# A change to a kernel

A Trainium2 kernel in Tile. Each change is traced through the code before it is run; then its result is given, and at the end why.

## The inputs

From the reference program:

~~~python
D_MODEL = 1024
BATCH = 1
SEQ = 512
DEPTH = 1
PLE_DIM = 256
BRANCH_WIDTH = 512
N_BRANCH = 3
SSM_WIDTH = BRANCH_WIDTH
SSM_GROUP = 16
SSM_GROUPS = SSM_WIDTH // SSM_GROUP
SSM_STATE = 64
DT_MIN = 1e-3
DT_MAX = 1e-1
CONV_WIDTH = BRANCH_WIDTH
CONV_TAPS = 3
HEAD_DIM = 64
N_Q_HEADS = BRANCH_WIDTH // HEAD_DIM
N_KV_HEADS = 2
GQA_GROUP = N_Q_HEADS // N_KV_HEADS
ATTN_WIDTH = N_Q_HEADS * HEAD_DIM
KV_WIDTH = N_KV_HEADS * HEAD_DIM
WINDOW = 128
BLOCK = WINDOW
ATTN_SCALE = 1.0 / math.sqrt(HEAD_DIM)
REL_BUCKETS = 32
REL_MAX_DIST = 128
FFN_HIDDEN = -(-8 * D_MODEL // (3 * 256)) * 256
RMS_EPS = 1e-6
IN_SIZES = (SSM_WIDTH, CONV_WIDTH, CONV_WIDTH, CONV_WIDTH, ATTN_WIDTH, KV_WIDTH, KV_WIDTH, N_BRANCH * D_MODEL)
IN_WIDTH = SSM_WIDTH + 3 * CONV_WIDTH + ATTN_WIDTH + 2 * KV_WIDTH + N_BRANCH * D_MODEL
kernel_name = "hybrid_s5_shortconv_swa_gated_trunk"
~~~

The reference program's inputs, by name, type and shape:

~~~text
x: float32 [1, 512, 1024]
p: float32 [1, 1, 512, 256]
rel_bias: float32 [32, 8]
norm_mix: float32 [1, 1024]
w_in: float32 [1, 1024, 5888]
ssm_lambda_re: float32 [1, 32, 64]
ssm_lambda_im: float32 [1, 32, 64]
ssm_b_re: float32 [1, 32, 64, 16]
ssm_b_im: float32 [1, 32, 64, 16]
ssm_c_re: float32 [1, 32, 16, 64]
ssm_c_im: float32 [1, 32, 16, 64]
ssm_d: float32 [1, 512]
ssm_log_dt: float32 [1, 32]
ssm_w_glu: float32 [1, 512, 512]
conv_w: float32 [1, 3, 512]
attn_sinks: float32 [1, 8]
w_branch: float32 [1, 3, 512, 1024]
w_out: float32 [1, 1024, 1024]
norm_ffn: float32 [1, 1024]
w_ffn_in: float32 [1, 1024, 5632]
w_ffn_out: float32 [1, 2816, 1024]
norm_ple: float32 [1, 1024]
w_ple_gate: float32 [1, 1024, 1024]
w_ple_proj: float32 [1, 256, 1024]
norm_final: float32 [1024]
~~~

## The kernel

This version passes the check below.

~~~python
import math
from collections import deque
from contextlib import ExitStack
import concourse.bass as bass
import concourse.tile as tile
from concourse import mybir
from concourse._compat import with_exitstack
F32 = mybir.dt.float32
F32R = mybir.dt.float32r
I32 = mybir.dt.int32
AF = mybir.ActivationFunctionType
ALU = mybir.AluOpType
PSUM = bass.MemoryType.PSUM
DRAM = bass.MemoryType.DRAM
T = 512
D = 1024
KD = D // 128
FFN = 2816
EPS = 1e-6
NEG = -1.0e30
MAGIC = 12582912.0
TWO_PI_DN = 6.28318500518798828125
INV_2PI = 1.0 / (2.0 * math.pi)
PI_C1 = 6.28125
PI_C2 = 0.0019350051879882812
PI_C3 = 2.0 * math.pi - PI_C1 - PI_C2
C_ID = 0
C_OH = 128
C_CI = 512
C_CM = 576
C_KI = 640
C_SG = 649
C_SP = 650
C_HP = 651
C_NH = 652
C_N = 656
def _const_table():
    import numpy as np
    c = np.zeros((128, C_N), np.float32)
    c[:, C_ID:C_ID + 128] = np.eye(128, dtype=np.float32)
    dist = np.arange(384) - 127
    ok = (dist >= 0) & (dist < 128)
    dc = np.clip(dist, 0, 127)
    df = np.maximum(dc, 1).astype(np.float32)
    large = 16 + (np.log(df / np.float32(16)) / np.float32(math.log(8.0)) * np.float32(16)).astype(np.int32)
    bucket = np.where(dc < 16, dc, np.minimum(large, 31))
    for e in range(384):
        if ok[e]:
            c[bucket[e], C_OH + e] = 1.0
        else:
            c[32, C_OH + e] = NEG
    c[:, C_CI:C_CI + 64] = np.arange(64, dtype=np.float32)
    c[:, C_CM:C_CM + 64] = 1.0
    c[:, C_CM] = 0.0
    c[:, C_KI:C_KI + 9] = 8.0 - np.arange(9, dtype=np.float32)
    c[:64, C_SG] = -1.0
    c[64:, C_SG] = 1.0
    c[:, C_SP] = c[:, C_SG] * np.float32(TWO_PI_DN)
    c[:, C_HP] = np.float32(math.pi / 2)
    c[:, C_NH] = -0.5
    return c
@with_exitstack
def hybrid_trunk_kernel(
    ctx: ExitStack,
    tc: tile.TileContext,
    x, p, rel_bias, norm_mix, w_in, lam_re, lam_im, b_re, b_im, c_re, c_im, ssm_d, log_dt,
    w_glu, conv_w, sinks, w_branch, w_out, norm_ffn, w_ffn_in, w_ffn_out, norm_ple,
    w_ple_gate, w_ple_proj, norm_final, cst_in, out,
):
    nc = tc.nc
    pe, act, dve, pool, sp = nc.tensor, nc.scalar, nc.vector, nc.gpsimd, nc.sync
    x2 = x[0]
    out2 = out[0]
    ctx.enter_context(tc.manual_schedule())
    def open_pool(stack, name, bufs=1, **kw):
        return stack.enter_context(tc.tile_pool(name=name, bufs=bufs, **kw))
    const = open_pool(ctx, "const")
    gainp = open_pool(ctx, "gain")
    rawp = open_pool(ctx, "raw", 2)
    hla = open_pool(ctx, "hla", 4)
    hpool = open_pool(ctx, "hT")
    sm = open_pool(ctx, "sm", 4)
    dram = open_pool(ctx, "dram", space=DRAM)
    psz = open_pool(ctx, "psz", 5, space=PSUM)
    pst = open_pool(ctx, "pst", 3, space=PSUM)
    def ps_z():
        return psz.tile([128, 512], F32, tag="z", name="z")
    def ps_t():
        return pst.tile([128, 512], F32, tag="t", name="t")
    cst = const.tile([128, C_N], F32, tag="cst", name="cst")
    ident = cst[:, C_ID:C_ID + 128]
    def ccol(i, n=1):
        return cst[:, i:i + n]
    halves = []
    slabs = []
    def add_slab(ap, k, n, axis):
        s = len(slabs)
        slabs.append(dict(ap=ap, k=k, n=n, raw=None))
        cnt = 2 if k * n == 2048 else 1
        for i in range(cnt):
            halves.append(dict(s=s, i=i, cnt=cnt, axis=axis, hl=None))
    def kn(ap):
        return ap.rearrange("(k p) n -> p k n", p=128)
    W_IN = w_in[0]
    add_slab(kn(w_ple_proj[0]), 2, 1024, "n")
    Z_ORDER = [0, 2, 20, 16, 18, 8, 12, 4, 10, 14, 6]
    for c in Z_ORDER:
        add_slab(kn(W_IN[:, c * 128:c * 128 + 256]), 8, 256, "n")
    def add_gate(r, pair):
        c0 = 2816 + r * 1024 + pair * 256
        add_slab(kn(W_IN[:, c0:c0 + 256]), 8, 256, "n")
    def add_branch(r, pair):
        add_slab(kn(w_branch[0, r][:, pair * 256:pair * 256 + 256]), 4, 256, "n")
    for r in (1, 2):
        for pair in range(4):
            add_gate(r, pair)
            add_branch(r, pair)
    add_gate(0, 0)
    add_slab(kn(w_glu[0]), 4, 512, "n")
    add_gate(0, 1)
    add_branch(0, 0)
    add_branch(0, 1)
    for pair in (2, 3):
        add_gate(0, pair)
        add_branch(0, pair)
    for n in range(2):
        for kk in range(2):
            add_slab(kn(w_out[0][kk * 512:kk * 512 + 512, n * 512:n * 512 + 512]), 4, 512, "k")
    CHUNKS = [(0, 8), (8, 8), (16, 6)]
    for h0, hn in CHUNKS:
        for j in range(h0, h0 + hn, 2):
            for ab in range(2):
                c0 = ab * FFN + j * 128
                add_slab(kn(w_ffn_in[0][:, c0:c0 + 256]), 8, 256, "n")
        for n in range(2):
            for k0 in range(0, hn, 4):
                kq = min(4, hn - k0)
                r0 = (h0 + k0) * 128
                add_slab(kn(w_ffn_out[0][r0:r0 + kq * 128, n * 512:n * 512 + 512]), kq, 512, "k")
    for n in range(2):
        for kk in range(2):
            add_slab(kn(w_ple_gate[0][kk * 512:kk * 512 + 512, n * 512:n * 512 + 512]), 4, 512, "k")
    state = dict(split=0, load=0, next=0, top=0, slot=0, pools=[hla] * 4)
    def emit_load():
        s = slabs[state["load"]]
        state["load"] += 1
        t = rawp.tile([128, 2048], F32, tag="raw", name="raw")
        v = t[:, 0:s["k"] * s["n"]].rearrange("p (k n) -> p k n", k=s["k"])
        sp.dma_start(out=v, in_=s["ap"])
        s["raw"] = v
    def emit_split():
        h = halves[state["split"]]
        state["split"] += 1
        while state["load"] <= h["s"]:
            emit_load()
        s = slabs[h["s"]]
        k, n, i = s["k"], s["n"], h["i"]
        if h["cnt"] == 1:
            src = s["raw"]
        elif h["axis"] == "n":
            n //= 2
            src = s["raw"][:, :, i * n:(i + 1) * n]
        else:
            k //= 2
            src = s["raw"][:, i * k:(i + 1) * k, :]
        pl = state["pools"][state["slot"] % len(state["pools"])]
        state["slot"] += 1
        hi = pl.tile([128, 1024], F32R, tag="hi", name="hi").rearrange("p (k n) -> p k n", k=k)
        lo = pl.tile([128, 1024], F32R, tag="lo", name="lo").rearrange("p (k n) -> p k n", k=k)
        act.copy(out=hi, in_=src)
        dve.tensor_tensor(lo, src, hi.bitcast(F32), ALU.subtract)
        h["hl"] = (hi, lo)
        nxt = h["s"] + 2
        while state["load"] < min(nxt, len(slabs)):
            emit_load()
    def ensure(h):
        while state["split"] <= min(h, len(halves) - 1):
            emit_split()
    def group(n):
        h = state["next"]
        state["next"] += n
        state["top"] = h + len(state["pools"]) - 1
        ensure(h + n - 1)
        return h
    def ahead(n=1):
        ensure(min(state["split"] + n - 1, state["top"]))
    def take():
        h = group(1)
        ensure(state["top"])
        return halves[h]["hl"]
    def take_n(n):
        h = group(n)
        return [halves[h + i]["hl"] for i in range(n)]
    def split_ap(src, hi, lo):
        act.copy(out=hi, in_=src)
        dve.tensor_tensor(lo, src, hi.bitcast(F32), ALU.subtract)
    def mm3(ps, wh, wl, ah, al, first, last):
        pe.matmul(ps, wh, ah, start=first, stop=False)
        pe.matmul(ps, wh, al, start=False, stop=False)
        pe.matmul(ps, wl, ah, start=False, stop=last)
    peq = deque()
    def pump():
        if peq:
            peq.popleft()()
        if len(peq) > 6:
            peq.popleft()()
    def flush():
        while peq:
            peq.popleft()()
    def gemm_T(ps, hl, m0, ah, al, kn_, t0=0, t1=T):
        hi, lo = hl
        for k in range(kn_):
            mm3(ps[:, t0:t1], hi[:, k, m0:m0 + 128], lo[:, k, m0:m0 + 128],
                ah[:, k, t0:t1], al[:, k, t0:t1], k == 0, k == kn_ - 1)
            pump()
    bg = []
    def step():
        flush()
        for g in list(bg):
            try:
                next(g)
            except StopIteration:
                bg.remove(g)
    def drain():
        while bg or peq:
            step()
    def rstd_of(xt, junk):
        ss = sm.tile([128, 1], F32, tag="ss", name="ss")
        act.activation(out=junk, in_=xt, func=AF.Square, accum_out=ss)
        ms = sm.tile([128, 1], F32, tag="ms", name="ms")
        dve.tensor_scalar(ms, ss, 1.0 / D, EPS, ALU.mult, ALU.add)
        rs = sm.tile([128, 1], F32, tag="rs", name="rs")
        pool.tensor_tensor(rs, ms, ccol(C_NH), ALU.pow)
        return rs
    def norm_a(np_, xt):
        xn = np_.tile([128, D], F32, tag="xn", name="xn")
        return xn, rstd_of(xt, xn)
    def norm_b(a, xt, gain):
        xn, rs = a
        dve.scalar_tensor_tensor(xn, xt, rs, gain, ALU.mult, ALU.mult)
        return xn
    def norm_pre(np_, xt, gain):
        return norm_b(norm_a(np_, xt), xt, gain)
    def norm_post(xn, dh, dl, t):
        for b in range(2):
            pt = ps_t()
            for k in range(4):
                pe.transpose(pt[:, k * 128:(k + 1) * 128], xn[:, (4 * b + k) * 128:(4 * b + k + 1) * 128], ident)
            v = pt.rearrange("p (k t) -> p k t", k=4)
            split_ap(v, dh[:, 4 * b:4 * b + 4, t * 128:(t + 1) * 128], dl[:, 4 * b:4 * b + 4, t * 128:(t + 1) * 128])
    def load_gain(v):
        g = gainp.tile([128, D], F32, tag="g", name="g")
        sp.dma_start(out=g, in_=v.partition_broadcast(128))
        return g
    def h_tiles():
        a = hpool.tile([128, KD, T], F32R, tag="h", name="h")
        b = hpool.tile([128, KD, T], F32R, tag="l", name="l")
        return a, b
    pp_d = dram.tile([T, D], F32, tag="pp", name="pp")
    su_d = dram.tile([512, 512], F32, tag="su", name="su")
    sy_d = dram.tile([512, 512], F32, tag="sy", name="sy")
    tb_d = dram.tile([128, 4 * 1536], F32, tag="tb", name="tb")
    bi_d = dram.tile([8, 384], F32, tag="bi", name="bi")
    pre = const.tile([128, 32, 9], F32, tag="pre", name="pre")
    pim = const.tile([128, 32, 9], F32, tag="pim", name="pim")
    mag8 = const.tile([128, 32], F32, tag="mag8", name="mag8")
    sink_b = const.tile([128, 8], F32, tag="sinkb", name="sink_b")
    vecs = const.tile([128, 16], F32, tag="vecs", name="vecs")
    ph1 = ExitStack()
    yp = open_pool(ph1, "yhl", 2, reuse_waits="tile")
    def y_tiles():
        a = yp.tile([128, 4, T], F32R, tag="yh", name="yh")
        b = yp.tile([128, 4, T], F32R, tag="yl", name="yl")
        return a, b
    st = ExitStack()
    stp = open_pool(st, "st", 2)
    pt_all = stp.tile([128, 4, 256], F32, tag="pin", name="pin", bufs=1)
    sp.dma_start(out=ident, in_=cst_in[:, C_ID:C_ID + 128])
    sp.dma_start(out=pt_all, in_=p[0, 0].rearrange("(t p) n -> p t n", p=128))
    emit_load()
    xts = []
    for t in range(4):
        xt = stp.tile([128, D], F32, tag="x", name="xt", bufs=3)
        sp.dma_start(out=xt, in_=x2[t * 128:(t + 1) * 128, :])
        xts.append(xt)
        if t == 0:
            sp.dma_start(out=cst[:, 128:C_N], in_=cst_in[:, 128:C_N])
            gain = load_gain(norm_mix[0])
    hTh, hTl = h_tiles()
    pTh = stp.tile([128, 2, T], F32R, tag="pth", name="pth", bufs=1)
    pTl = stp.tile([128, 2, T], F32R, tag="ptl", name="ptl", bufs=1)
    for k in range(2):
        pt = ps_t()
        for t in range(4):
            pe.transpose(pt[:, t * 128:(t + 1) * 128], pt_all[:, t, k * 128:(k + 1) * 128], ident)
        split_ap(pt, pTh[:, k], pTl[:, k])
    hl0, hl1 = take_n(2)
    xns = []
    n0 = {}
    def na(t):
        n0[t] = norm_a(stp, xts[t])
    def nb(t):
        xns.append(norm_b(n0[t], xts[t], gain))
    def pp_tile(t):
        po = stp.tile([128, D], F32, tag="po", name="po")
        for n, (wh, wl) in enumerate((hl0, hl1)):
            ps = ps_z()
            for k in range(2):
                a, b = pTh[:, k, t * 128:(t + 1) * 128], pTl[:, k, t * 128:(t + 1) * 128]
                pe.matmul(ps, a, wh[:, k], start=(k == 0), stop=False)
                pe.matmul(ps, a, wl[:, k], start=False, stop=False)
                pe.matmul(ps, b, wh[:, k], start=False, stop=(k == 1))
            if n == 0:
                act.copy(out=po[:, 0:512], in_=ps)
            else:
                dve.tensor_copy(po[:, 512:1024], ps)
        sp.dma_start(out=pp_d[t * 128:(t + 1) * 128, :], in_=po)
    def post0(t):
        norm_post(xns[t], hTh, hTl, t)
    na(0)
    na(1)
    nb(0)
    pp_tile(0)
    nb(1)
    ahead()
    pp_tile(1)
    na(2)
    nb(2)
    post0(0)
    pp_tile(2)
    na(3)
    nb(3)
    post0(1)
    pp_tile(3)
    ahead()
    def exp_small(tp, o, xin, shp):
        xc = tp.tile(shp, F32, tag="e_xc", name="e_xc")
        tt = tp.tile(shp, F32, tag="e_tt", name="e_tt")
        nn = tp.tile(shp, F32, tag="e_n", name="e_n")
        r = tp.tile(shp, F32, tag="e_r", name="e_r")
        q = tp.tile(shp, F32, tag="e_q", name="e_q")
        sh = tp.tile(shp, I32, tag="e_sh", name="e_sh")
        m = MAGIC + 127.0
        dve.tensor_scalar(xc, xin, -87.0, 88.0, ALU.max, ALU.min)
        dve.tensor_scalar(tt, xc, 1.4426950408889634, m, ALU.mult, ALU.add)
        dve.tensor_scalar(nn, tt, -m, None, ALU.add)
        dve.tensor_scalar(sh, tt.bitcast(I32), 23, None, ALU.logical_shift_left)
        dve.scalar_tensor_tensor(r, nn, -0.693359375, xc, ALU.mult, ALU.add)
        dve.scalar_tensor_tensor(r, nn, 2.12194440e-4, r, ALU.mult, ALU.add)
        dve.tensor_scalar(q, r, 1.0 / 5040.0, 1.0 / 720.0, ALU.mult, ALU.add)
        dve.tensor_tensor(q, q, r, ALU.mult)
        for c in (1.0 / 120.0, 1.0 / 24.0, 1.0 / 6.0, 0.5, 1.0):
            dve.scalar_tensor_tensor(q, q, c, r, ALU.add, ALU.mult)
        dve.scalar_tensor_tensor(o, q, 1.0, sh.bitcast(F32), ALU.add, ALU.mult)
    def turns(t, n):
        dve.tensor_scalar(n, t, MAGIC, -MAGIC, ALU.add, ALU.add)
        dve.tensor_tensor(t, t, n, ALU.subtract)
        dve.scalar_tensor_tensor(n, t, -1.0, t, ALU.mult, ALU.max)
    def prep_gen(tp):
        vr = tp.tile([16, 128], F32, tag="vr", name="vr")
        act.dma_start(out=vr[0:4], in_=ssm_d[0].rearrange("(a b) -> a b", b=128))
        act.dma_start(out=vr[4:16], in_=conv_w[0].rearrange("k (a b) -> (k a) b", b=128))
        rb = tp.tile([64, 8], F32, tag="rb", name="rb")
        dve.memset(rb[32:64], 1.0)
        act.dma_start(out=rb[0:32], in_=rel_bias)
        act.dma_start(out=sink_b, in_=sinks[0].partition_broadcast(128))
        lam = tp.tile([32, 2, 2, 64], F32, tag="lam", name="lam")
        for i, l in enumerate((lam_re, lam_im)):
            for j in range(2):
                act.dma_start(out=lam[:, i, j, :], in_=l[0])
        ldt = tp.tile([128, 32], F32, tag="ldt", name="ldt")
        act.dma_start(out=ldt, in_=log_dt[0].partition_broadcast(128))
        bt = tp.tile([32, 2, 1024], F32, tag="bt", name="bt")
        act.dma_start(out=bt[:, 0, :], in_=b_re[0].rearrange("g n p -> g (n p)"))
        act.dma_start(out=bt[:, 1, :], in_=b_im[0].rearrange("g n p -> g (n p)"))
        ctt = tp.tile([128, 4, 2, 64], F32, tag="ctt", name="ctt")
        act.dma_start(out=ctt[:, :, 0, :], in_=c_re[0].rearrange("(a g) p n -> (g p) a n", a=4))
        act.dma_start(out=ctt[:, :, 1, :], in_=c_im[0].rearrange("(a g) p n -> (g p) a n", a=4))
        yield
        ps = ps_t()
        pe.transpose(ps[:, 0:16], vr, ident[0:16, 0:16])
        dve.tensor_copy(vecs, ps[:, 0:16])
        ps = ps_t()
        pe.matmul(ps[0:8, 0:384], rb[0:33], cst[0:33, C_OH:C_OH + 384], start=True, stop=True)
        bo = tp.tile([8, 384], F32, tag="bo", name="bo")
        dve.tensor_copy(bo, ps[0:8, 0:384])
        sp.dma_start(out=bi_d, in_=bo)
        ps = ps_t()
        for i in range(2):
            pe.transpose(ps[:, i * 32:(i + 1) * 32], lam[:, i].rearrange("g j n -> g (j n)"), ident[0:32, 0:32])
        lt = tp.tile([128, 2, 32], F32, tag="lt", name="lt")
        dve.tensor_copy(lt, ps[:, 0:64].rearrange("p (i g) -> p i g", i=2))
        ps = ps_t()
        bv = bt.rearrange("g i (n q) -> g i n q", q=16)
        for q in range(16):
            pe.transpose(ps[:, q * 32:(q + 1) * 32], bv[:, :, :, q].rearrange("g i n -> g (i n)"), ident[0:32, 0:32])
        S3 = [128, 32, 16]
        T1 = tp.tile(S3, F32, tag="T1", name="T1")
        T2 = tp.tile(S3, F32, tag="T2", name="T2")
        psv = ps.rearrange("p (q g) -> p g q", q=16)
        act.copy(out=T1, in_=psv)
        act.copy(out=T2[0:64], in_=psv[64:128])
        act.copy(out=T2[64:128], in_=psv[0:64])
        tabs = tp.tile([128, 4, 512], F32, tag="tabs", name="tabs")
        ps = ps_t()
        for a in range(4):
            pe.transpose(ps[:, a * 128:(a + 1) * 128], ctt[:, a].rearrange("p i n -> p (i n)"), ident)
        act.copy(out=tabs[0:64, 2], in_=ps[0:64])
        act.mul(out=tabs[64:128, 2], in_=ps[64:128], mul=-1.0)
        act.mul(out=tabs[0:64, 3], in_=ps[64:128], mul=-1.0)
        act.mul(out=tabs[64:128, 3], in_=ps[0:64], mul=-1.0)
        yield
        LR, LI = lt[:, 0], lt[:, 1]
        S = [128, 32]
        def small(n):
            return tp.tile(S, F32, tag=n, name=n)
        dt, lr, mag, ang = small("dt"), small("lr"), small("mag"), small("ang")
        exp_small(tp, dt, ldt, S)
        dve.tensor_tensor(lr, LR, dt, ALU.mult)
        dve.tensor_tensor(ang, LI, dt, ALU.mult)
        exp_small(tp, mag, lr, S)
        n1, f1 = small("n1"), small("f1")
        dve.tensor_scalar(n1, ang, INV_2PI, MAGIC, ALU.mult, ALU.add)
        dve.tensor_scalar(n1, n1, -MAGIC, None, ALU.add)
        dve.scalar_tensor_tensor(f1, n1, -PI_C1, ang, ALU.mult, ALU.add)
        dve.scalar_tensor_tensor(f1, n1, -PI_C2, f1, ALU.mult, ALU.add)
        dve.scalar_tensor_tensor(f1, n1, -PI_C3, f1, ALU.mult, ALU.add)
        dve.tensor_scalar(f1, f1, INV_2PI, 0.5, ALU.mult, ALU.min)
        dve.tensor_scalar(f1, f1, -0.5, None, ALU.max)
        yield
        S9 = [128, 32, 9]
        tk = tp.tile(S9, F32, tag="tk", name="tk")
        nk = tp.tile(S9, F32, tag="nk", name="nk")
        mg = tp.tile(S9, F32, tag="mg", name="mg")
        dve.tensor_tensor(tk, f1.unsqueeze(2).to_broadcast(S9),
                          ccol(C_KI, 9).unsqueeze(1).to_broadcast(S9), ALU.mult)
        turns(tk, nk)
        act.activation(out=pim, in_=tk, func=AF.Sin, scale=TWO_PI_DN)
        act.activation(out=pre, in_=nk, func=AF.Sin, scale=-TWO_PI_DN, bias=ccol(C_HP))
        dve.memset(mg[:, :, 8:9], 1.0)
        dve.tensor_copy(mg[:, :, 7:8], mag.unsqueeze(2))
        dve.tensor_tensor(mg[:, :, 6:7], mg[:, :, 7:8], mg[:, :, 7:8], ALU.mult)
        dve.tensor_tensor(mg[:, :, 4:6], mg[:, :, 6:8], mg[:, :, 6:7].to_broadcast([128, 32, 2]), ALU.mult)
        dve.tensor_tensor(mg[:, :, 0:4], mg[:, :, 4:8], mg[:, :, 4:5].to_broadcast([128, 32, 4]), ALU.mult)
        dve.tensor_copy(mag8.unsqueeze(2), mg[:, :, 0:1])
        dve.tensor_tensor(pim, pim, mg, ALU.mult)
        dve.tensor_tensor(pre, pre, mg, ALU.mult)
        f8, n8 = small("f8"), small("n8")
        dve.tensor_scalar(f8, f1, 8.0, None, ALU.mult)
        dve.tensor_scalar(n8, f8, MAGIC, -MAGIC, ALU.add, ALU.add)
        dve.tensor_tensor(f8, f8, n8, ALU.subtract)
        yield
        SC = [128, 32, 64]
        th = tp.tile(SC, F32, tag="bt", name="th")
        nh = tp.tile(SC, F32, tag="nh", name="nh")
        dve.tensor_tensor(th, f8.unsqueeze(2).to_broadcast(SC), ccol(C_CI, 64).unsqueeze(1).to_broadcast(SC), ALU.mult)
        turns(th, nh)
        for tg, off, kw in ((th, 1024, dict(scale=ccol(C_SP))), (nh, 512, dict(scale=-TWO_PI_DN, bias=ccol(C_HP)))):
            for ct in range(4):
                v = tg[:, ct * 8:ct * 8 + 8].rearrange("p g c -> p (g c)")
                act.activation(out=v, in_=v, func=AF.Sin, **kw)
            sp.dma_start(out=tb_d.rearrange("p (a n) -> p a n", a=4)[:, :, off:off + 512],
                         in_=tg.rearrange("p (a g) c -> p a (g c)", a=4))
        yield
        den, nr, cr, ci, t1 = small("den"), small("nr"), small("cr"), small("ci"), small("t1")
        a_re, a_im = pre[:, :, 7], pim[:, :, 7]
        dve.tensor_tensor(den, LR, LR, ALU.mult)
        dve.tensor_tensor(t1, LI, LI, ALU.mult)
        dve.tensor_tensor(den, den, t1, ALU.add)
        dve.reciprocal(den, den)
        dve.tensor_scalar(nr, a_re, -1.0, None, ALU.add)
        dve.tensor_tensor(cr, nr, LR, ALU.mult)
        dve.tensor_tensor(t1, a_im, LI, ALU.mult)
        dve.tensor_tensor(cr, cr, t1, ALU.add)
        dve.tensor_tensor(cr, cr, den, ALU.mult)
        dve.tensor_tensor(ci, a_im, LR, ALU.mult)
        dve.tensor_tensor(t1, nr, LI, ALU.mult)
        dve.tensor_tensor(ci, ci, t1, ALU.subtract)
        dve.tensor_tensor(ci, ci, den, ALU.mult)
        scr, sci = small("scr"), small("sci")
        dve.tensor_scalar(scr, cr, ccol(C_SG), None, ALU.mult)
        dve.tensor_scalar(sci, ci, ccol(C_SG), None, ALU.mult)
        yield
        m1 = tp.tile(S3, F32, tag="m1", name="m1")
        def bc(a):
            return a.unsqueeze(2).to_broadcast(S3)
        bb = tabs[:, 0].rearrange("p (g q) -> p g q", q=16)
        bs = tabs[:, 1].rearrange("p (g q) -> p g q", q=16)
        dve.tensor_tensor(bb, T1, bc(cr), ALU.mult)
        dve.tensor_tensor(m1, T2, bc(sci), ALU.mult)
        dve.tensor_tensor(bb, bb, m1, ALU.add)
        m2 = tp.tile(S3, F32, tag="m1", name="m1")
        dve.tensor_tensor(bs, T2, bc(scr), ALU.mult)
        dve.tensor_tensor(m2, T1, bc(ci), ALU.mult)
        dve.tensor_tensor(bs, bs, m2, ALU.subtract)
        yield
        for ct in range(4):
            sp.dma_start(out=tb_d[:, ct * 1536:ct * 1536 + 512].rearrange("p (a n) -> p a n", a=4),
                         in_=tabs[:, :, ct * 128:(ct + 1) * 128])
        yield
    pr = ExitStack()
    prp = open_pool(pr, "prep", side="right")
    bg.append(prep_gen(prp))
    step()
    def z_tile():
        hl = take()
        ps = ps_z()
        gemm_T(ps, hl, 0, hTh, hTl, KD)
        return ps
    def u_out(n, ps):
        uP = prp.tile([128, 8, 64], F32, tag="uP", name="uP", bufs=2)
        act.copy(out=uP, in_=ps.rearrange("p (c j) -> p j c", j=8))
        sp.dma_start(out=su_d[n * 128:(n + 1) * 128, :], in_=uP.rearrange("p j c -> p (j c)"))
    hu = take_n(3)
    pu = [ps_z() for _ in range(3)]
    gemm_T(pu[0], hu[0], 0, hTh, hTl, KD, 0, 256)
    post0(2)
    gemm_T(pu[1], hu[1], 0, hTh, hTl, KD, 0, 256)
    post0(3)
    step()
    gemm_T(pu[2], hu[2], 0, hTh, hTl, KD, 0, 256)
    st.close()
    for n in range(3):
        gemm_T(pu[n], hu[n], 0, hTh, hTl, KD, 256, 512)
        u_out(n, pu[n])
    step()
    u_out(3, z_tile())
    step()
    at = ExitStack()
    ap_ = open_pool(at, "attn")
    KH = [ap_.tile([128, T], F32R, tag=f"KH{v}", name="KH") for v in range(2)]
    KL = [ap_.tile([128, T], F32R, tag=f"KL{v}", name="KL") for v in range(2)]
    ps = z_tile()
    for v in range(2):
        src = ps[64 * v:64 * v + 64]
        for o in (0, 64):
            act.copy(out=KH[v][o:o + 64], in_=src)
            dve.tensor_tensor(KL[v][o:o + 64], src, KH[v][o:o + 64].bitcast(F32), ALU.subtract)
    step()
    ps = z_tile()
    vT = ap_.tile([128, T], F32, tag="vT", name="vT")
    act.copy(out=vT, in_=ps)
    bias = ap_.tile([128, 8, 256], F32, tag="bias", name="bias")
    bsrc = bi_d[:, :]
    sp.dma_start(out=bias, in_=bass.AP(tensor=bsrc.tensor, offset=bsrc.offset, ap=[[1, 128], [384, 8], [1, 256]]))
    vh = ap_.tile([128, 4, 128], F32R, tag="vh", name="vh")
    vl = ap_.tile([128, 4, 128], F32R, tag="vl", name="vl")
    step()
    Q = []
    for c in range(4):
        ps = z_tile()
        if c == 0:
            pt = ps_t()
            for b in range(4):
                pe.transpose(pt[:, b * 128:(b + 1) * 128], vT[:, b * 128:(b + 1) * 128], ident)
            split_ap(pt.rearrange("p (b n) -> p b n", b=4), vh, vl)
        for o in range(2):
            q = ap_.tile([128, T], F32R, tag=f"Q{2 * c + o}", name="Q")
            src = ps[64 * o:64 * o + 64]
            hi = q[64 * o:64 * o + 64]
            act.mul(out=hi, in_=src, mul=0.125)
            dve.scalar_tensor_tensor(q[64 - 64 * o:128 - 64 * o], src, 0.125, hi.bitcast(F32), ALU.mult, ALU.subtract)
            Q.append(q)
        step()
    drain()
    pr.close()
    sfp = open_pool(at, "smax")
    cvp = open_pool(at, "conv")
    yah, yal = y_tiles()
    ych, ycl = y_tiles()
    class Unit:
        pass
    def qk_parts(u):
        kv, blk = u.kv, u.blk
        ks, kw, k0 = u.ks, u.kw, blk * 128 - (128 - u.ks)
        u.s = sfp.tile([128, 4, 256], F32, tag="s", name="s_t", bufs=4)
        u.mx = sm.tile([128, 4], F32, tag="mx", name="mx")
        def pair(pr_):
            pq = ps_t()
            for hh in range(2):
                q = Q[4 * kv + 2 * pr_ + hh][:, blk * 128:(blk + 1) * 128]
                o = pq[:, hh * 256:hh * 256 + kw]
                pe.matmul(o, q, KH[kv][:, k0:k0 + kw], start=True, stop=False)
                pe.matmul(o, q, KL[kv][:, k0:k0 + kw], start=False, stop=True)
            for hh in range(2):
                h = 2 * pr_ + hh
                brev = bias[:, 4 * kv + h, ::-1]
                dve.tensor_tensor_reduce(u.s[:, h, ks:256], pq[:, hh * 256:hh * 256 + kw], brev[:, ks:256],
                                         1.0, sink_b[:, 4 * kv + h:4 * kv + h + 1],
                                         ALU.add, ALU.max, u.mx[:, h:h + 1])
            if pr_ == 0:
                return
            nm = sm.tile([128, 4], F32, tag="nm", name="nm")
            dve.tensor_scalar(nm, u.mx, -1.0, None, ALU.mult)
            dn = sm.tile([128, 4], F32, tag="dn", name="dn")
            sx = sm.tile([128, 4], F32, tag="sx", name="sx")
            for h in range(4):
                act.activation(out=u.s[:, h, ks:256], in_=u.s[:, h, ks:256], func=AF.Exp,
                               bias=nm[:, h:h + 1], accum_out=dn[:, h:h + 1])
            dve.tensor_tensor(sx, nm, sink_b[:, 4 * kv:4 * kv + 4], ALU.add)
            act.activation(out=sx, in_=sx, func=AF.Exp)
            dve.tensor_tensor(dn, dn, sx, ALU.add)
            dve.reciprocal(dn, dn)
            for h in range(4):
                dve.tensor_scalar(u.s[:, h, ks:256], u.s[:, h, ks:256], dn[:, h:h + 1], None, ALU.mult)
        return [lambda: pair(0), lambda: pair(1)]
    def tr_parts(u):
        u.PT = []
        def one(half):
            pt = ps_t()
            for h in range(4):
                pe.transpose(pt[:, h * 128:(h + 1) * 128], u.s[:, h, half * 128:(half + 1) * 128], ident)
            Ph = sfp.tile([128, 512], F32R, tag=f"Ph{half}", name="Ph")
            Pl = sfp.tile([128, 512], F32R, tag=f"Pl{half}", name="Pl")
            split_ap(pt, Ph, Pl)
            u.PT.append((u.blk - 1 + half, Ph, Pl))
        return [lambda h=h: one(h) for h in range(u.ks // 128, 2)]
    def pv_parts(u):
        def go():
            kv, blk = u.kv, u.blk
            po = ps_t()
            for i, (kb, Ph, Pl) in enumerate(u.PT):
                wv = vh[:, kb, 64 * kv:64 * kv + 64]
                wl = vl[:, kb, 64 * kv:64 * kv + 64]
                mm3(po[0:64], wv, wl, Ph, Pl, i == 0, i == len(u.PT) - 1)
            pv = po[0:64].rearrange("p (a b t) -> p b a t", a=2, b=2)
            for o in range(2):
                dh = yah[64 * o:64 * o + 64, 2 * kv:2 * kv + 2, blk * 128:(blk + 1) * 128]
                dl = yal[64 * o:64 * o + 64, 2 * kv:2 * kv + 2, blk * 128:(blk + 1) * 128]
                split_ap(pv[:, o], dh, dl)
        return [go]
    units = []
    for blk in range(4):
        for kv in range(2):
            u = Unit()
            u.kv, u.blk, u.ks = kv, blk, (0 if blk else 128)
            u.kw = 256 - u.ks
            units.append(u)
    def attn_gen():
        n = len(units)
        for i in range(n + 4):
            if 0 <= i - 4:
                peq.extend(pv_parts(units[i - 4]))
            if 0 <= i - 3 < n:
                peq.extend(tr_parts(units[i - 3]))
            if i < n:
                peq.extend(qk_parts(units[i]))
            yield
    bg.append(attn_gen())
    step()
    for pair in range(2):
        cc, acc = [], []
        for i in range(2):
            ps = z_tile()
            c = cvp.tile([128, T], F32, tag="cc", name="cc", bufs=2)
            act.copy(out=c, in_=ps)
            cc.append(c)
            step()
        for i in range(2):
            ch = 2 * pair + i
            ps = z_tile()
            v = cvp.tile([128, T + 2], F32, tag="v", name="v")
            dve.memset(v[:, 0:2], 0.0)
            dve.tensor_tensor(v[:, 2:T + 2], ps, cc[i], ALU.mult)
            a = cvp.tile([128, T], F32, tag="acc", name="acc", bufs=2)
            def tap(k):
                return vecs[:, 4 + 4 * k + ch:5 + 4 * k + ch]
            dve.tensor_scalar(a, v[:, 0:T], tap(0), None, ALU.mult)
            dve.scalar_tensor_tensor(a, v[:, 1:T + 1], tap(1), a, ALU.mult, ALU.add)
            dve.scalar_tensor_tensor(a, v[:, 2:T + 2], tap(2), a, ALU.mult, ALU.add)
            acc.append(a)
            step()
        for i in range(2):
            ch = 2 * pair + i
            ps = z_tile()
            dve.tensor_tensor(acc[i], ps, acc[i], ALU.mult)
            split_ap(acc[i], ych[:, ch], ycl[:, ch])
            step()
    drain()
    at.close()
    mg_st = ExitStack()
    mp = open_pool(mg_st, "merge")
    merged = mp.tile([128, KD, T], F32, tag="merged", name="merged")
    sst = ExitStack()
    sgp = [open_pool(sst, "sg"), 2]
    sp_ = open_pool(sst, "ssm", 2)
    dbuf = sp_.tile([128, 8, 8, 16], F32, tag="D", name="dbuf", bufs=1)
    pool.memset(dbuf, 0.0)
    ybox = []
    SE = [128, 8, 8, 16]
    SC = [128, 8, 64]
    def ssm_gen(ct):
        rows = slice(ct * 128, (ct + 1) * 128)
        g0 = ct * 8
        tb = sp_.tile([128, 512], F32, tag="tb", name="tb")
        sp.dma_start(out=tb, in_=tb_d[:, ct * 1536:ct * 1536 + 512])
        uu = sp_.tile(SC, F32, tag="uu", name="uu")
        for j in range(8):
            sp.dma_start(out=uu[16 * j:16 * j + 16],
                         in_=su_d[rows, j * 64:(j + 1) * 64].rearrange("(g q) c -> q g c", q=16))
        def t3(i):
            return tb[:, i * 128:(i + 1) * 128].rearrange("p (g q) -> p g q", q=16)
        def t4(i):
            return t3(i).unsqueeze(2).to_broadcast(SE)
        def p4(tab, m0):
            return tab[:, g0:g0 + 8, m0:m0 + 8].unsqueeze(3).to_broadcast(SE)
        yield
        E = sp_.tile(SE, F32, tag="EW", name="E", bufs=3)
        tmp = sp_.tile(SE, F32, tag="ewt", name="ewt", bufs=1)
        dve.tensor_tensor(E, t4(0), p4(pre, 1), ALU.mult)
        pool.tensor_tensor(tmp, t4(1), p4(pim, 1), ALU.mult)
        dve.tensor_tensor(E, E, tmp, ALU.add)
        yield
        kps = ps_t()
        ET = sp_.tile([128, 8, 128], F32, tag="ET", name="ET", bufs=1)
        def k_one(g):
            pe.matmul(kps[:, g * 16:(g + 1) * 16], E[:, g].rearrange("p m q -> p (m q)"), t3(2)[:, g],
                      start=True, stop=True)
            if g == 7:
                ko = sp_.tile([128, 128], F32, tag="ko", name="ko")
                act.copy(out=ko, in_=kps[:, 0:128])
                for i in range(8):
                    sp.dma_start(out=dbuf[0:128 - 16 * i, i].rearrange("p g q -> p (g q)"), in_=ko[16 * i:128])
        def e_tr(b):
            pt = ps_t()
            for g in range(4):
                pe.transpose(pt[:, g * 128:(g + 1) * 128], E[:, 4 * b + g].rearrange("p m q -> p (m q)"), ident)
            act.copy(out=ET[:, 4 * b:4 * b + 4].rearrange("p g n -> p (g n)"), in_=pt)
        for b in range(2):
            peq.append(lambda b=b: e_tr(b))
        for g in range(0, 8, 2):
            peq.append(lambda g=g: (k_one(g), k_one(g + 1)))
        W = sp_.tile(SE, F32, tag="EW", name="W", bufs=3)
        tmp = sp_.tile(SE, F32, tag="ewt", name="ewt", bufs=1)
        dve.tensor_tensor(W, t4(2), p4(pre, 0), ALU.mult)
        pool.tensor_tensor(tmp, t4(3), p4(pim, 0), ALU.mult)
        dve.tensor_tensor(W, W, tmp, ALU.add)
        mt = sp_.tile(SC, F32, tag="mt", name="mt", bufs=1)
        dve.tensor_tensor(mt, mag8[:, g0:g0 + 8].unsqueeze(2).to_broadcast(SC),
                          ccol(C_CM, 64).unsqueeze(1).to_broadcast(SC), ALU.mult)
        cs = sp_.tile([128, 2, 512], F32, tag="cs", name="cs", bufs=1)
        sp.dma_start(out=cs, in_=tb_d[:, ct * 1536 + 512:(ct + 1) * 1536].rearrange("p (a n) -> p a n", a=2))
        cosT = cs[:, 0].rearrange("p (g c) -> p g c", g=8)
        sinT = cs[:, 1].rearrange("p (g c) -> p g c", g=8)
        yield
        vps = ps_t()
        v3 = vps.rearrange("p (g c) -> p g c", g=8)
        box = {}
        def v_one(g):
            pe.matmul(vps[:, g * 64:(g + 1) * 64], ET[:, g], uu[:, g], start=True, stop=True)
            if g < 7:
                return
            vsw = sp_.tile(SC, F32, tag="sa", name="vsw")
            act.copy(out=vsw[0:64], in_=v3[64:128])
            act.copy(out=vsw[64:128], in_=v3[0:64])
            G = sp_.tile(SC, F32, tag="sb", name="G")
            dve.tensor_tensor(G, v3, cosT, ALU.mult)
            pool.tensor_tensor(vsw, vsw, sinT, ALU.mult)
            dve.tensor_tensor(G, G, vsw, ALU.subtract)
            R = sp_.tile(SC, F32, tag="sa", name="R")
            dve.tensor_tensor_scan(R.rearrange("p g c -> p (g c)"), mt.rearrange("p g c -> p (g c)"),
                                   G.rearrange("p g c -> p (g c)"), 0.0, ALU.mult, ALU.add)
            gsw = sp_.tile(SC, F32, tag="sc", name="gsw")
            act.copy(out=gsw[0:64], in_=R[64:128])
            act.copy(out=gsw[64:128], in_=R[0:64])
            sv = sp_.tile(SC, F32, tag="sb", name="sv")
            dve.memset(sv[:, :, 0:1], 0.0)
            dve.tensor_tensor(sv[:, :, 1:64], R[:, :, 0:63], cosT[:, :, 0:63], ALU.mult)
            pool.tensor_tensor(gsw, gsw, sinT, ALU.mult)
            dve.tensor_tensor(sv[:, :, 1:64], sv[:, :, 1:64], gsw[:, :, 0:63], ALU.add)
            box["sv"] = sv
        for g in range(0, 8, 2):
            peq.append(lambda g=g: (v_one(g), v_one(g + 1)))
        yield
        Dg = sp_.tile(SE, F32, tag="EW", name="Dg", bufs=3)
        act.copy(out=Dg, in_=dbuf.rearrange("p i g q -> p g i q"))
        yield
        yield
        yps = ps_t()
        def y_one(g):
            o = yps[:, g * 64:(g + 1) * 64]
            pe.matmul(o, W[:, g].rearrange("p i q -> p (i q)"), box["sv"][:, g], start=True, stop=False)
            pe.matmul(o, Dg[:, g].rearrange("p i q -> p (i q)"), uu[:, g], start=False, stop=True)
            if g < 7:
                return
            ys = sp_.tile(SC, F32, tag="ya", name="ys", bufs=1)
            act.copy(out=ys, in_=yps.rearrange("p (g c) -> p g c", g=8))
            for i in range(8):
                sp.dma_start(out=sy_d[rows, i * 64:(i + 1) * 64].rearrange("(g q) c -> q g c", q=16),
                             in_=ys[16 * i:16 * i + 16])
            un = sp_.tile(SC, F32, tag="un", name="un", bufs=1)
            sp.dma_start(out=un, in_=su_d[rows, :].rearrange("p (j c) -> p j c", j=8))
            yr = sp_.tile(SC, F32, tag="yb", name="yr", bufs=1)
            sp.dma_start(out=yr, in_=sy_d[rows, :].rearrange("p (i c) -> p i c", i=8))
            box["un"], box["yr"] = un, yr
        for g in range(8):
            peq.append(lambda g=g: y_one(g))
        yield
        yield
        yield
        yield
        un, yr = box["un"], box["yr"]
        yc = sp_.tile(SC, F32, tag="ya", name="yc", bufs=1)
        dve.scalar_tensor_tensor(yc, un[:, ::-1, :], vecs[:, ct:ct + 1], yr, ALU.mult, ALU.add)
        qq = sp_.tile(SC, F32, tag="un", name="qq", bufs=1)
        pool.tensor_tensor(qq, yc, yc, ALU.mult)
        dve.tensor_scalar(qq, qq, 0.044715, 1.0, ALU.mult, ALU.add)
        dve.tensor_tensor(qq, qq, yc, ALU.mult)
        act.activation(out=qq, in_=qq, func=AF.Sigmoid, scale=1.5957691216057308)
        yu = sp_.tile([128, T], F32, tag="yb", name="yu", bufs=1)
        dve.tensor_tensor(yu.rearrange("p (c i) -> p i c", i=8)[:, ::-1, :], yc, qq, ALU.mult)
        if not ybox:
            ybox.append(y_tiles())
        split_ap(yu, ybox[0][0][:, ct], ybox[0][1][:, ct])
        yield
    slot_n = [0]
    SSM_SLOTS = {0: 0, 5: 1, 10: 2, 15: 3}
    def slot():
        if slot_n[0] in SSM_SLOTS:
            bg.append(ssm_gen(SSM_SLOTS[slot_n[0]]))
        slot_n[0] += 1
        step()
    def gates():
        r = []
        for i in range(2):
            ps = z_tile()
            sg = sgp[0].tile([128, T], F32, tag="sg", name="sg", bufs=sgp[1])
            act.activation(out=sg, in_=ps, func=AF.Sigmoid)
            r.append(sg)
            slot()
        return r
    def branch(d0, sgs, yh, yl, mode, mh=None, ml=None):
        hl = take()
        for i in range(2):
            d = d0 + i
            ps = ps_z()
            gemm_T(ps, hl, i * 128, yh, yl, 4)
            if mode == 0:
                dve.tensor_tensor(merged[:, d], ps, sgs[i], ALU.mult)
                continue
            dve.tensor_tensor(sgs[i], ps, sgs[i], ALU.mult)
            dve.tensor_tensor(merged[:, d], merged[:, d], sgs[i], ALU.add)
            if mode == 2:
                split_ap(merged[:, d], mh[:, d], ml[:, d])
        slot()
    slot()
    for d0 in range(0, 8, 2):
        branch(d0, gates(), ych, ycl, 0)
    for d0 in range(0, 8, 2):
        branch(d0, gates(), yah, yal, 1)
    sg0 = gates()
    drain()
    ysh, ysl = ybox[0]
    yfh, yfl = y_tiles()
    h_glu = take_n(2)
    for m in range(4):
        ps = ps_z()
        gemm_T(ps, h_glu[m // 2], (m % 2) * 128, ysh, ysl, 4)
        sg = sp_.tile([128, T], F32, tag="sa", name="gs")
        act.activation(out=sg, in_=ps, func=AF.Sigmoid)
        yv = sp_.tile([128, T], F32, tag="sc", name="yv")
        dve.tensor_tensor(yv, ysh[:, m].bitcast(F32), ysl[:, m].bitcast(F32), ALU.add)
        dve.tensor_tensor(yv, yv, sg, ALU.mult)
        split_ap(yv, yfh[:, m], yfl[:, m])
    sst.close()
    sgp[0], sgp[1] = mp, 4
    mst = ExitStack()
    mhp = open_pool(mst, "mhl", side="right")
    mh = mhp.tile([128, KD, T], F32R, tag="mh", name="mh")
    ml = mhp.tile([128, KD, T], F32R, tag="ml", name="ml")
    sg1 = gates()
    branch(0, sg0, yfh, yfl, 2, mh, ml)
    branch(2, sg1, yfh, yfl, 2, mh, ml)
    for d0 in (4, 6):
        branch(d0, gates(), yfh, yfl, 2, mh, ml)
    mg_st.close()
    ph1.close()
    xp = open_pool(ctx, "xres")
    hlb = open_pool(ctx, "hlb", 3)
    state["pools"] = [hla] * 4 + [hlb] * 3
    state["slot"] = 4
    xr = xp.tile([128, 4, D], F32, tag="xr", name="xr")
    sp.dma_start(out=xr, in_=x2.rearrange("(t p) d -> p t d", p=128))
    wk = open_pool(ctx, "work", 2)
    gain = load_gain(norm_ffn[0])
    def accum(t, n, ps):
        dst = xr[:, t, n * 512:(n + 1) * 512]
        dve.tensor_tensor(dst, ps, dst, ALU.add)
    def td_mm(ps, ah, al, kk, ts, hi, lo, k, last, ns=slice(0, 512)):
        pe.matmul(ps, ah[:, kk, ts], hi[:, k, ns], start=(kk == 0), stop=False)
        pe.matmul(ps, ah[:, kk, ts], lo[:, k, ns], start=False, stop=False)
        pe.matmul(ps, al[:, kk, ts], hi[:, k, ns], start=False, stop=last)
    def td_outer_k(ah, al, kn_, n):
        pss = [ps_z() for _ in range(4)]
        for h in range(kn_ // 2):
            hi, lo = take()
            for t in range(4):
                for k in range(2):
                    kk = 2 * h + k
                    td_mm(pss[t], ah, al, kk, slice(t * 128, (t + 1) * 128), hi, lo, k, kk == kn_ - 1)
        for t in range(4):
            accum(t, n, pss[t])
    def td_gemm(ah, al, kn_, pre_fn=None, post_fn=None):
        td_outer_k(ah, al, kn_, 0)
        if pre_fn is None:
            td_outer_k(ah, al, kn_, 1)
            return
        nh = kn_ // 2
        h0 = group(nh)
        for t in range(4):
            ahead()
            ps = ps_z()
            for kk in range(kn_):
                hi, lo = halves[h0 + kk // 2]["hl"]
                td_mm(ps, ah, al, kk, slice(t * 128, (t + 1) * 128), hi, lo, kk % 2, kk == kn_ - 1)
                if kk == 2 and t >= 2:
                    post_fn(t - 2)
            accum(t, 1, ps)
            pre_fn(t)
    class Norm:
        def __init__(self, gain):
            self.gain, self.xn, self.h = gain, {}, None
        def pre(self, t):
            self.xn[t] = norm_pre(wk, xr[:, t], self.gain)
        def post(self, t):
            if self.h is None:
                self.h = h_tiles()
            norm_post(self.xn[t], self.h[0], self.h[1], t)
    nf = Norm(gain)
    td_gemm(mh, ml, 8, nf.pre, nf.post)
    mst.close()
    fst = ExitStack()
    fp = open_pool(fst, "ffn")
    gain = load_gain(norm_ple[0])
    npl = Norm(gain)
    for ci, (h0, hn) in enumerate(CHUNKS):
        gh = fp.tile([128, 8, T], F32R, tag="gh", name="gh")
        gl = fp.tile([128, 8, T], F32R, tag="gl", name="gl")
        for j in range(0, hn, 2):
            sil = []
            first = ci == 0 and j == 0
            if first:
                hTh, hTl = nf.h
                hls, pf = take_n(4), []
                for i in range(4):
                    ahead()
                    ps = ps_z()
                    pf.append(ps)
                    gemm_T(ps, hls[i], 0, hTh, hTl, KD, 0, 256)
                    if i in (0, 2):
                        nf.post(2 + i // 2)
            for i in range(2):
                if first:
                    ps = pf[i]
                    gemm_T(ps, hls[i], 0, hTh, hTl, KD, 256, 512)
                else:
                    ps = z_tile()
                s = fp.tile([128, T], F32, tag="sil", name="sil", bufs=3)
                act.activation(out=s, in_=ps, func=AF.Silu)
                sil.append(s)
            for i in range(2):
                if first:
                    ps = pf[2 + i]
                    gemm_T(ps, hls[2 + i], 0, hTh, hTl, KD, 256, 512)
                else:
                    ps = z_tile()
                dve.tensor_tensor(sil[i], ps, sil[i], ALU.mult)
                split_ap(sil[i], gh[:, j + i], gl[:, j + i])
        if ci == 2:
            td_gemm(gh, gl, hn, npl.pre, npl.post)
        else:
            td_gemm(gh, gl, hn)
    fst.close()
    ep = open_pool(ctx, "ple")
    gain = load_gain(norm_final)
    ppt = ep.tile([128, 4, D], F32, tag="ppt", name="ppt")
    sp.dma_start(out=ppt, in_=pp_d.rearrange("(t p) d -> p t d", p=128))
    xg = ep.tile([128, 4, D], F32, tag="xg", name="xg")
    ssq = ep.tile([128, 4, 4], F32, tag="ssq", name="ssq")
    ah, al = npl.h
    def finish(t, ps, c0, w, si):
        cs = slice(c0, c0 + w)
        sg = ep.tile([128, 512], F32, tag="pg", name="pg", bufs=3)
        act.activation(out=sg[:, 0:w], in_=ps, func=AF.Sigmoid)
        dve.tensor_tensor(sg[:, 0:w], sg[:, 0:w], ppt[:, t, cs], ALU.mult)
        dve.tensor_tensor(xr[:, t, cs], xr[:, t, cs], sg[:, 0:w], ALU.add)
        act.activation(out=sg[:, 0:w], in_=xr[:, t, cs], func=AF.Square, accum_out=ssq[:, t, si:si + 1])
        dve.tensor_tensor(xg[:, t, cs], xr[:, t, cs], gain[:, cs], ALU.mult)
    for n in range(2):
        h0 = group(4)
        for t in range(4):
            ahead()
            ts = slice(t * 128, (t + 1) * 128)
            pieces = [(0, 512)] if n == 0 or t < 3 else [(0, 256), (256, 256)]
            for pi, (c0, w) in enumerate(pieces):
                ps = ps_z()
                for kk in range(8):
                    hi, lo = halves[h0 + kk // 2]["hl"]
                    td_mm(ps[:, 0:w], ah, al, kk, ts, hi, lo, kk % 2, kk == 7, slice(c0, c0 + w))
                    if n == 0 and t < 2 and kk == 3:
                        npl.post(2 + t)
                finish(t, ps[:, 0:w], n * 512 + c0, w, n + pi)
            if n == 0:
                continue
            ss = sm.tile([128, 1], F32, tag="ss", name="ss")
            dve.tensor_tensor(ss, ssq[:, t, 0:1], ssq[:, t, 1:2], ALU.add)
            if len(pieces) == 2:
                dve.tensor_tensor(ss, ss, ssq[:, t, 2:3], ALU.add)
            ms = sm.tile([128, 1], F32, tag="ms", name="ms")
            dve.tensor_scalar(ms, ss, 1.0 / D, EPS, ALU.mult, ALU.add)
            rs = sm.tile([128, 1], F32, tag="rs", name="rs")
            pool.tensor_tensor(rs, ms, ccol(C_NH), ALU.pow)
            for hf in range(2):
                cs = slice(hf * 512, hf * 512 + 512)
                if hf == 0:
                    act.activation(out=xg[:, t, cs], in_=xg[:, t, cs], func=AF.Copy, scale=rs)
                else:
                    dve.tensor_scalar(xg[:, t, cs], xg[:, t, cs], rs, None, ALU.mult)
                sp.dma_start(out=out2[t * 128:(t + 1) * 128, cs], in_=xg[:, t, cs])
_INS = ['x', 'p', 'rel_bias', 'norm_mix', 'w_in', 'ssm_lambda_re', 'ssm_lambda_im', 'ssm_b_re', 'ssm_b_im',
        'ssm_c_re', 'ssm_c_im', 'ssm_d', 'ssm_log_dt', 'ssm_w_glu', 'conv_w', 'attn_sinks', 'w_branch', 'w_out',
        'norm_ffn', 'w_ffn_in', 'w_ffn_out', 'norm_ple', 'w_ple_gate', 'w_ple_proj', 'norm_final']
_OUTS = [((1, 512, 1024), 'float32')]
def kernel(**inputs):
    import numpy as _np
    import concourse.bacc as _bacc
    import concourse.tile as _tile
    from concourse import mybir as _mybir
    from concourse.bass_utils import run_bass_kernel_spmd as _run
    nc = _bacc.Bacc("TRN2", target_bir_lowering=False, num_devices=1)
    arrays, args = {}, []
    named = [(n, inputs[n]) for n in _INS] + [("shape_consts", _const_table())]
    for name, a in named:
        a = _np.ascontiguousarray(a)
        arrays[f"in_{name}_dram"] = a
        args.append(nc.dram_tensor(f"in_{name}_dram", a.shape, _mybir.dt.from_np(a.dtype), kind="ExternalInput").ap())
    for i, (shape, dtype) in enumerate(_OUTS):
        dt = _mybir.dt.from_np(_np.dtype(dtype))
        args.append(nc.dram_tensor(f"out_{i}_dram", shape, dt, kind="ExternalOutput").ap())
    with _tile.TileContext(nc) as tc:
        hybrid_trunk_kernel(tc, *args)
    r = _run(nc, [arrays], core_ids=[0])
    got = tuple(r.results[0][f"out_{i}_dram"] for i in range(len(_OUTS)))
    return got[0]
~~~

## The check

Each version is built for the chip and then run in the instruction-level simulator with its race detector on. The run must end, and the outputs must be finite and agree with the reference within bounds. A version can fail by a data race, a semaphore race, a deadlock, NaN or inf, wrong values, a read of memory that it has not written, or a refusal by the build. The simulator fills memory that was never written with NaN and refuses most reads of bytes that still belong to an earlier tile. Tile gives a tile its slot at its first write; tiles of one tag take their slots in the order in which the code first writes them, while other ready work may be reordered; a deadlock over slots is found when the kernel is built.

## Change 1, to the kernel above

~~~diff
--- before.py
+++ after.py
@@ -280,12 +280,14 @@
     emit_load()
     xts = []
     for t in range(4):
-        xt = stp.tile([128, D], F32, tag="x", name="xt", bufs=3)
+        xt = stp.tile([128, D], F32, tag="x", name="xt", bufs=4)
         sp.dma_start(out=xt, in_=x2[t * 128:(t + 1) * 128, :])
         xts.append(xt)
         if t == 0:
+            gain = load_gain(norm_mix[0])
+        if t == 1:
             sp.dma_start(out=cst[:, 128:C_N], in_=cst_in[:, 128:C_N])
-            gain = load_gain(norm_mix[0])
+            emit_load()
     hTh, hTl = h_tiles()
     pTh = stp.tile([128, 2, T], F32R, tag="pth", name="pth", bufs=1)
     pTl = stp.tile([128, 2, T], F32R, tag="ptl", name="ptl", bufs=1)
@@ -302,7 +304,6 @@
     def nb(t):
         xns.append(norm_b(n0[t], xts[t], gain))
     def pp_tile(t):
-        po = stp.tile([128, D], F32, tag="po", name="po")
         for n, (wh, wl) in enumerate((hl0, hl1)):
             ps = ps_z()
             for k in range(2):
@@ -310,11 +311,12 @@
                 pe.matmul(ps, a, wh[:, k], start=(k == 0), stop=False)
                 pe.matmul(ps, a, wl[:, k], start=False, stop=False)
                 pe.matmul(ps, b, wh[:, k], start=False, stop=(k == 1))
+            po = stp.tile([128, 512], F32, tag="po", name="po")
             if n == 0:
-                act.copy(out=po[:, 0:512], in_=ps)
+                act.copy(out=po, in_=ps)
             else:
-                dve.tensor_copy(po[:, 512:1024], ps)
-        sp.dma_start(out=pp_d[t * 128:(t + 1) * 128, :], in_=po)
+                dve.tensor_copy(po, ps)
+            sp.dma_start(out=pp_d[t * 128:(t + 1) * 128, n * 512:n * 512 + 512], in_=po)
     def post0(t):
         norm_post(xns[t], hTh, hTl, t)
     na(0)
@@ -322,13 +324,13 @@
     nb(0)
     pp_tile(0)
     nb(1)
-    ahead()
+    na(2)
     pp_tile(1)
-    na(2)
+    na(3)
     nb(2)
     post0(0)
     pp_tile(2)
-    na(3)
+    ahead()
     nb(3)
     post0(1)
     pp_tile(3)
@@ -358,24 +360,24 @@
         dve.scalar_tensor_tensor(n, t, -1.0, t, ALU.mult, ALU.max)
     def prep_gen(tp):
         vr = tp.tile([16, 128], F32, tag="vr", name="vr")
-        act.dma_start(out=vr[0:4], in_=ssm_d[0].rearrange("(a b) -> a b", b=128))
-        act.dma_start(out=vr[4:16], in_=conv_w[0].rearrange("k (a b) -> (k a) b", b=128))
+        sp.dma_start(out=vr[0:4], in_=ssm_d[0].rearrange("(a b) -> a b", b=128))
+        sp.dma_start(out=vr[4:16], in_=conv_w[0].rearrange("k (a b) -> (k a) b", b=128))
         rb = tp.tile([64, 8], F32, tag="rb", name="rb")
         dve.memset(rb[32:64], 1.0)
-        act.dma_start(out=rb[0:32], in_=rel_bias)
-        act.dma_start(out=sink_b, in_=sinks[0].partition_broadcast(128))
+        sp.dma_start(out=rb[0:32], in_=rel_bias)
+        sp.dma_start(out=sink_b, in_=sinks[0].partition_broadcast(128))
         lam = tp.tile([32, 2, 2, 64], F32, tag="lam", name="lam")
         for i, l in enumerate((lam_re, lam_im)):
             for j in range(2):
-                act.dma_start(out=lam[:, i, j, :], in_=l[0])
+                sp.dma_start(out=lam[:, i, j, :], in_=l[0])
         ldt = tp.tile([128, 32], F32, tag="ldt", name="ldt")
-        act.dma_start(out=ldt, in_=log_dt[0].partition_broadcast(128))
+        sp.dma_start(out=ldt, in_=log_dt[0].partition_broadcast(128))
         bt = tp.tile([32, 2, 1024], F32, tag="bt", name="bt")
-        act.dma_start(out=bt[:, 0, :], in_=b_re[0].rearrange("g n p -> g (n p)"))
-        act.dma_start(out=bt[:, 1, :], in_=b_im[0].rearrange("g n p -> g (n p)"))
+        sp.dma_start(out=bt[:, 0, :], in_=b_re[0].rearrange("g n p -> g (n p)"))
+        sp.dma_start(out=bt[:, 1, :], in_=b_im[0].rearrange("g n p -> g (n p)"))
         ctt = tp.tile([128, 4, 2, 64], F32, tag="ctt", name="ctt")
-        act.dma_start(out=ctt[:, :, 0, :], in_=c_re[0].rearrange("(a g) p n -> (g p) a n", a=4))
-        act.dma_start(out=ctt[:, :, 1, :], in_=c_im[0].rearrange("(a g) p n -> (g p) a n", a=4))
+        sp.dma_start(out=ctt[:, :, 0, :], in_=c_re[0].rearrange("(a g) p n -> (g p) a n", a=4))
+        sp.dma_start(out=ctt[:, :, 1, :], in_=c_im[0].rearrange("(a g) p n -> (g p) a n", a=4))
         yield
         ps = ps_t()
         pe.transpose(ps[:, 0:16], vr, ident[0:16, 0:16])
~~~

### Trace

1. The diff, hunk by hunk.
- Input loop: tag `x` in `stp` goes from `bufs=3` to 4. `load_gain(norm_mix[0])` stays at t == 0, while the `cst[:, 128:C_N]` DMA moves to t == 1. A second `emit_load()` at t == 1 touches tag `raw`.
- `pp_tile`: `po` shrinks from [128, 1024] to [128, 512], with one tile, one copy and one DMA to `pp_d` per n.
- Prologue order: `na(2)` moves before `pp_tile(1)`, `na(3)` before `nb(2)` and `post0(0)`, and the first `ahead()` after `pp_tile(2)`. Tags `xn`, `ss`, `ms`, `rs`, `t` and `z` and the hi/lo splits are touched.
- `prep_gen`: small loads move from `act.dma_start` to `sp.dma_start`.

2. Space. Tag `x` grows from 12 to 16 KiB per partition. Tag `po` has the pool's 2 buffers and falls from 8 to 4 KiB. The net growth in `stp` is zero, so no sum is needed.

3. Do the moved constants arrive too late for a reader? `ident` is columns 0:128 and is still loaded first. The first reader of the rest is `ccol(C_NH)` in `rstd_of`, called by `na(0)` after the loop. The DMA at t == 1 is written before that and Tile adds the wait. `gain` is written at t == 0 and first read by `nb(0)`. Closed.

4. Does the early load break `raw`? Slab 0 is loaded before the loop and slab 1 at t == 1, into the two slots. `take_n(2)` splits halves 0 and 1, both of slab 0 (2 * 1024 = 2048, `cnt` 2). `nxt` is 2 and `load` is already 2, so nothing more is loaded. The first `ahead()` splits half 2 (slab 1), giving `nxt` 3, and slab 2 takes slab 0's slot, whose two splits were written earlier. The second `ahead()` splits half 3. `group(2)` set `top` to 3, so both calls stay in range, and four `hla` slots hold halves 0 to 3. Closed.

5. `po` and `pp_d`. For t = 0, n = 0 writes columns 0:512 and n = 1 writes 512:1024; the same holds up to t = 3, so all 512 rows are covered. Each tile is wholly written by its copy before its DMA. Two slots rotate: the n = 0 tile of t = 1 waits for the first store of t = 0, which is earlier on `sp`. Closed.

6. The `sp` loads of `prep_gen` write the same tiles and bytes as before; `dve.memset(rb[32:64], 1.0)` still covers row 32 of `rb[0:33]`. Both queues are HWDGE issuers. By the Trainium skill's page on DMA, the same queue gives no completion order, but each consumer here is another engine for which Tile makes the semaphore wait. Closed.

7. Tag `xn` has no `bufs` of its own, so it has the two slots of `stp`. Its first write is in `rstd_of`: `act.activation(out=junk, in_=xt, func=AF.Square, accum_out=ss)`, on ScalarE. Its last readers are the eight PE transposes of `post0(t)`. Assignment: xn0 slot 0, xn1 slot 1, xn2 slot 0, xn3 slot 1. So Square 2 waits for the transposes of `post0(0)`, and Square 3 for those of `post0(1)`.

8. New ScalarE order: Square 0, Square 1, `po` copy t=0, Square 2, `po` copy t=1, Square 3, two `hi` copies of `post0(0)`, `po` copy t=2, the `ahead` split, two copies of `post0(1)`. New PE order: pp 0, pp 1, transposes of `post0(0)`, pp 2, transposes of `post0(1)`, pp 3.

9. Does Square 2 hang? It needs PE to pass pp 0, pp 1 and `post0(0)`. pp 0 uses z slots 0 and 1, pp 1 slots 2 and 3, with no wait. xn0 is final after `nb(0)`. Tag `t` has three slots: the `p` transposes took 0 and 1, `post0(0)` b=0 takes 2, b=1 takes 0, freed by the earlier `split_ap(pt, pTh[:, k], pTl[:, k])` for k=0. PE reaches the end of `post0(0)` without any later ScalarE instruction. Square 2 proceeds.

10. Does Square 3 proceed? pp 2 takes z slots 4 and 0; slot 0 was freed by the t=0 `po` copy, before Square 3. `post0(1)` b=0 takes t slot 1, freed by the `p` split of k=1. `post0(1)` b=1 takes t slot 2, which still holds b=0 of `post0(0)`. Its release needs `act.copy(out=hi, in_=src)` and the subtraction of that block. That copy stands after Square 3 in the ScalarE order.

11. The cycle: Square 3 waits for xn1's slot, hence for `post0(1)` b=1 transposes; these wait for t slot 2; that waits for the ScalarE copy of `post0(0)` b=0; that is queued behind Square 3. The Trainium skill's page on PSUM states that the ScalarE queue is strict FIFO, so the engine cannot overtake a blocked Square.

12. Did the old order hold the same cycle? There `na(3)` came after `post0(0)` and `pp_tile(2)`. The copies freeing t slot 2 were ahead of Square 3, and the subtraction followed `nb(2)`, which needs only Square 2. PE could finish `post0(1)` and release xn1. The old `na(2)` already stood before `post0(0)`, so waits on later-written readers are permitted, but only one Square ran ahead. The new text puts a second one ahead of the copies.

13. Can scheduling dissolve it? The kernel enters `tc.manual_schedule()`, which points to the written order on each engine. A scheduler that hoists the ready `hi` copies over Square 3 would break the cycle; the printed lines show nothing that asks for this. Enlarging `x` removes an input wait but leaves `xn` at two slots.

14. Weighing: loads, `po`, constants and space close. The one fault is the cycle over tags `xn` and `t`, met in the prologue on every run that keeps the written order. The forecast is a slot deadlock found when the kernel is built, with the remaining doubt in whether ready copies may be moved over the blocked Square.

Verdict before the run: it deadlocks (chance of passing: 17 in 100).

### Result

The version deadlocked.

~~~text
DeadlockException: Deadlock detected!
Tile t_263 (needed by I-264, InstMatmult from kernel.py::248) is waiting for a slot of tag 't' (without tag= or offset=, a tile's tag is its name) of pool 'pst' (bufs=3); all of that tag's slots are held by t_215, t_222, t_256.
Tile xn_207 (needed by I-209, InstActivation from kernel.py::229) is waiting for a slot of tag 'xn' (without tag= or offset=, a tile's tag is its name) of pool 'st' (bufs=2); all of that tag's slots are held by xn_151, xn_180.
If the tiles on a line above must be live at the same time, raise bufs= for their tag or give some of them another tag.
  line 1042, in kernel: with _tile.TileContext(nc) as tc:
~~~

## Trying a fix

Step 11 found this cycle: xn_207 is the fourth xn, waiting on xn_151, with xn_180 the third; t_263 waits behind t_215, the first block of post0(0). Square 3 must follow that block's copies; a third xn buffer would cost 4 KiB per partition.

~~~diff
--- before.py
+++ after.py
@@ -327,7 +327,7 @@
     na(2)
     pp_tile(1)
-    na(3)
     nb(2)
     post0(0)
+    na(3)
     pp_tile(2)
     ahead()
~~~

The copies and subtractions of post0(0) now precede Square 3 and its statistics on ScalarE and VectorE. PE can pass pp_tile(2), whose z slots 4 and 0 are free without a later copy, and finish post0(1), which frees xn slot 1. No space is added. The copies of pp_tile(2) still queue behind Square 3, but no PE instruction before its release needs them. Remaining doubt lies in faults the build had not reached. Chance of passing: 92 in 100.

The patched version passed the check.

The run confirms that the written order is free of the cycle and the outputs agree; the patched version was not run on a chip. The patch cures the fault. It gives up issuing Square 3 ahead of `post0(0)`, though `na(3)` still stands ahead of `pp_tile(2)`, earlier than before the change. A third `xn` buffer would also break the cycle on paper, since Square 3 would then wait for the transposes of `post0(0)` instead of those of `post0(1)`, but neither this nor whether its 4 KiB fits was tested. No other hunk was tested alone.

## Why change 1 failed

The deciding rule comes from the code and the message: under `tc.manual_schedule()` the copy and the subtraction that together free t slot 2 did not both get past the blocked `na(3)`, and a tag's slot is reused only when the readers of the tile that holds it are done. The copy is written behind Square 3 on ScalarE. The subtraction is written behind the `tensor_scalar` of `na(3)` on VectorE, which needs the sum that Square 3 writes.

The version before the change had the same two `xn` and three `t` slots. What protected it was `na(3)` standing after `post0(0)`, whose ScalarE copies were then ahead of Square 3 and whose VectorE subtractions were ahead of the `tensor_scalar` of `na(3)`.

On a chip. The build stops while the instructions are being ordered, so no program exists and nothing reaches a chip.

The trace in hindsight. Steps 7 to 11 decided it, with step 10 finding the link, and they hold. The message bears out step 9 as well, since the tile of `na(2)` had already obtained its slot. Step 13 is wrong that hoisting the `hi` copies over Square 3 would break the cycle: t slot 2 also needs the subtraction, which stands on VectorE behind the `tensor_scalar` of `na(3)`, and that one waits for Square 3. The message shows that the slot was not released; it does not show by itself which of the two readers was missing. The trace named no second fault, and the patched version, which moves `na(3)` alone, showed none in the check.

To carry over. When a change issues a producer further ahead under a manual schedule, check for each reused slot whether its last readers need another tag's slot that is freed only by an instruction written behind that producer on the same engine, or behind an instruction that waits for the producer on another engine.
